# A change to a kernel

A Trainium2 kernel in raw Bass. Each change is traced through the code before it is run; then its result is given, and at the end why.

## The inputs

From the reference program:

~~~python
D_MODEL = 2048
BATCH = 1
SEQ = 256
DEPTH = 1
MIX_WIDTH = D_MODEL // 2
N_BRANCHES = 3
EPS = 1e-6
CHUNK = 128
GM_WIDTH = MIX_WIDTH
GM_GROUP_CH = 128
GM_GROUPS = GM_WIDTH // GM_GROUP_CH
S5_WIDTH = MIX_WIDTH
S5_GROUP_CH = 16
S5_GROUPS = S5_WIDTH // S5_GROUP_CH
S5_STATE = 64
DT_MIN = 1e-3
DT_MAX = 1e-1
SB_WIDTH = MIX_WIDTH
SB_HEAD_DIM = 128
SB_HEADS = SB_WIDTH // SB_HEAD_DIM
SB_BLOCK = 128
PROJ_COLS = 2 * GM_WIDTH + S5_WIDTH + 3 * SB_WIDTH + N_BRANCHES * D_MODEL
D_FF = 4 * D_MODEL
CHUNK_2 = 64
D_A = 768
K_A = 31
POOL_WINDOWS = (2, 4, 8, 16)
N_POOL_GROUPS = 4
POOL_GROUP = 128
D_B = N_POOL_GROUPS * POOL_GROUP
D_C = 768
K_C = 3
D_IN = 2 * D_A + D_B + 3 * D_C
N_BRANCH = 3
D_FF_2 = 4 * D_MODEL
_first_inputs = second_inputs
_narrow_inputs = second_inputs
_drawn_inputs = setup_inputs
def setup_inputs(seed=0):
    out = dict(first_inputs(seed))
    for name, value in second_inputs(seed + 1).items():
        if name != "x":
            out[name + "_2"] = value
    return out
def setup_inputs(seed=0):
    import zlib
    import numpy as np
    out = dict(_drawn_inputs(seed))
    spreads = {}
    factors = {'gm_norm_g': 3.339,
     's5_lambda_re': 64.0,
     's5_lambda_im': 30.184,
     's5_log_dt': 30.168,
     's5_b_re': 42.136,
     's5_b_im': 42.216,
     's5_c_re': 41.984,
     's5_c_im': 41.72,
     's5_b_glu': 29.852}
    for name, (base, spread) in spreads.items():
        noise = np.random.default_rng([zlib.crc32(name.encode()), seed]).standard_normal(out[name].shape)
        drawn = base * np.exp(spread * noise) if base else spread * noise
        out[name] = __import__('jax').numpy.asarray(drawn.astype(out[name].dtype))
    for name, factor in factors.items():
        out[name] = (out[name] * factor).astype(out[name].dtype)
    return out
~~~

## The kernel

This version passes the check below. Parts that the changes do not touch are left out, as marked.

~~~python
from contextlib import ExitStack
import numpy as np
import concourse.bass as bass
from concourse import mybir
F32 = mybir.dt.float32
F32R = mybir.dt.float32r
ALU = mybir.AluOpType
ACT = mybir.ActivationFunctionType
P = 128
D = 2048
L = 256
EPS = 1e-6
# ... lines 13 to 19 left out
NVEC = 118
V_N1, V_N2, V_MIX, V_MLP, V_GB, V_LG, V_LB, V_DB, V_PS, V_FIN, V_SD = 0, 16, 32, 48, 64, 72, 78, 84, 90, 94, 110
# ... lines 22 to 35 left out
def build(nc, a, out):
    ctx = ExitStack()
    def sem(name):
        return ctx.enter_context(nc.semaphore(name))
    def sb(name, shape, dt=F32, to=ctx):
        n = int(np.prod(shape[1:]))
        whole = -(-n // 32) * 32
        t = to.enter_context(nc.sbuf_tensor(name, [P, whole], dt))
        names = "abc"[:len(shape) - 1]
        return t[:, 0:n].rearrange(f"p ({' '.join(names)}) -> p {' '.join(names)}", **dict(zip(names, shape[1:])))
# ... lines 46 to 106 left out
    def last(*name):
        return UE[B[name]]
# ... lines 109 to 111 left out
    raw = [sem(f"raw{i}_landed") for i in range(NRAW)]
    hi, lo, mm = sem("unit_hi"), sem("unit_lo"), sem("unit_matmul")
    acc = [sem(f"acc{i}_evicted") for i in range(2)]
    full = [sem(f"tb{i}_full") for i in range(4)]
    free = [sem(f"tb{i}_free") for i in range(4)]
    ld = {n: sem("ld_" + n) for n in ("vec", "s5p", "cst", "s5b", "s5bt", "gmg", "gw", "s5c", "dw", "bgl", "x", "fg", "bglu2", "pm",
                                      "wgrp", "fg2")}
    ld_xt = [sem(f"ld_xt{k}") for k in range(8)]
    ld_x0 = [sem(f"ld_x0_{k}") for k in range(8)]
# ... lines 121 to 127 stand in the diff
    gx_done, powers, c_done, ws_done = sem("gain_x2"), sem("s5_powers"), sem("s5_c"), sem("gm_tril")
    ca_done, ab_done = sem("s5_ca"), sem("s5_ab")
    scan, ug_done = sem("s5_scan"), sem("s5_gelu")
    vn_done, sig, mgv = sem("gm_v_norm"), sem("gate_sigmoid"), sem("merged")
# ... lines 132 to 139 stand in the diff
    pool_hi = sem("pool_hi")
    x5_done, y_out, y_out_a = sem("final_gain"), sem("final_out"), sem("final_out_scalar")
    X = sb("X", [P, 2, D])
    XTH, XTL = sb("XTH", [P, 16, L], F32R), sb("XTL", [P, 16, L], F32R)
# ... lines 144 to 147 left out
    BS = sb("BS", [P, 2, 1024], to=pre)
    ABT = sb("ABT", [P, 2, 8, P], to=pre)
    pre.close()
    YAH, YAL = sb("YAH", [P, 8, L], F32R), sb("YAL", [P, 8, L], F32R)
    CST = sb("CST", [P, 5 * P])
    VEC = sb("VEC", [P, NVEC])
# ... lines 154 to 162 left out
    TB = [ctx.enter_context(nc.psum_tensor(f"TB{i}", [P, 512], F32)) for i in range(4)]
# ... lines 164 to 175 left out
    gain_x2 = stat(16)
# ... lines 177 to 212 left out
    CTV, CAV = ([t[:, i, :].rearrange("p (j c) -> p j c", c=32) for i in range(2)] for t in (CT, CA_))
    m1 = ExitStack()
# ... lines 215 to 221 stand in the diff
    MG = sb("MG", [P, 2, D], to=two)
    ZA = MG[:, :, :].rearrange("p a n -> p (a n)")[:, 0:3072].rearrange("p (a n) -> p a n", a=2)
    ZB = MG[:, :, :].rearrange("p a n -> p (a n)")[:, 3072:4096].rearrange("p (a n) -> p a n", a=2)
    ZCb = sb("ZCb", [P, 2 * 2304], to=two)
    ZC = ZCb[:, :].rearrange("p (a n) -> p a n", a=2)
    SG2 = ZCb[:, 0:2 * D].rearrange("p (a n) -> p a n", a=2)
    UA = sb("UA", [P, 6, 30 + L], to=two)
# ... lines 229 to 234 left out
    WG = sb("WG", [P, 4, P], to=two)
    WGC = sb("WGC", [P, 6, L], to=two)
    two.close()
    BG = VT[:, :, :].rearrange("p a n -> p (a n)")
    FG = ZCb[:, 0:D]
    m2 = ExitStack()
# ... lines 241 to 247 stand in the diff
    def banks(task, n, of):
        for i in range(n):
            b = of[i % len(of)]
            used[b] += 1
            TBU[task, i] = (b, used[b])
    banks("ab", 4, (0, 1, 2, 3))
# ... lines 254 to 258 left out
    banks("gm1", 4, (2, 3))
    for n in range(4):
        banks(("y", n), 1, (n,))
    banks("glu", 4, (0, 1, 2, 3))
    banks("at_t", 8, (0, 1, 2, 3))
    for hg in range(2):
# ... lines 265 to 290 stand in the diff
    at("x_norm", 10, 5)
    at("s5_mat", 14, 8)
# ... lines 293 to 324 left out
    for g, c in GATES:
        shut = 1 if c == 3 else 2
        at_front(("gate", g), last(g, c) + shut)
        at_front(("sigm", g), last(g, c) + shut + 1)
    for br in ("ba", "bc", "bb", "b2b", "b2c", "b2a"):
        for c in range(4):
# ... lines 331 to 353 stand in the diff
        at(("ev", "za"), max(last("za", c), last("o1", 7, 3) + 11))
    at(("ev", "za"), 560)
# ... lines 356 to 375 left out
    def evicted(e, *name):
        b = B[name]
        e.wait_ge(acc[b % 2], b // 2 + 1)
    def multiplied(e, *name):
        e.wait_ge(mm, last(*name) + 1)
    def filled(e, *use):
        b, n = TBU[use]
        e.wait_ge(full[b], n)
        return TB[b]
    def emptied(e, *use):
        b, n = TBU[use]
        e.wait_ge(free[b], n)
    def freed(ins, *use):
# ... lines 389 to 394 stand in the diff
            stream(u, lambda: [next(live[t], None) for t in before[u] if t in live])
            for t in behind[u]:
# ... lines 397 to 400 left out
    def _(e):
        e.dma_start(VEC[:, :], a["vecs"]).then_inc(ld["vec"], 16)
# ... lines 403 to 413 left out
        for u in range(NU):
            if u < len(early):
                dst, src, landed = early[u]
                e.dma_start(dst, src).then_inc(landed, 16)
            for n, (g, c) in enumerate(GATES):
                if u == first(g, c) + 6:
                    if n >= 2:
                        evicted(e, *GATES[n - 2])
# ... lines 422 to 424 left out
            if u == 132:
                for k in range(4):
# ... lines 427 to 434 stand in the diff
                e.dma_start(FG, row(a["final_g"], D)).then_inc(ld["fg"], 16)
                e.dma_start(BG, row(a["b_glu_2"][0], 1536)).then_inc(ld["bglu2"], 16)
# ... lines 437 to 455 stand in the diff
                e.wait_ge(lo, u - NRAW + 1)
            e.dma_start(RAW[u % NRAW][:, :, 0:n], w[2 * i * P:(2 * i + 2) * P, c0:c0 + n].rearrange("(t p) n -> p t n", p=P)
                        ).then_inc(raw[u % NRAW], 16)
        for c in range(2):
            for half in range(2):
# ... lines 461 to 464 left out
                e.dma_start(o[half, :, 1024 * c:1024 * c + 1024], X[:, half, 1024 * c:1024 * c + 1024]).then_inc(stored, 16)
        e.wait_ge(stored, 64)
    @blk.tensor
    def _(e):
        def bank(*use):
            b, n = TBU[use]
            if n > 1:
                e.wait_ge(free[b], n - 1)
            return TB[b], full[b]
        def transposes(t, src, n=2):
            for m in range(n):
                for half in range(2):
                    ins = e.transpose(t[:, m * L + half * P:m * L + half * P + P], src(m, half), IDENT)
            return ins
        def operands(b, i):
# ... lines 480 to 485 left out
            if kind == "b2b" and name[1] == 0:
                emptied(e, "wg", i)
            if kind in ("glu", "bb", "b2c", "b2a") and name[1] == 0:
                e.wait_ge(put_lo, PUT0[{"glu": "gt", "bb": "yb", "b2c": "yc2", "b2a": "ya2"}[kind]] + i + 1)
            if kind in ("ba", "glu", "bc", "bb", "b2b", "b2c", "b2a"):
# ... lines 491 to 504 stand in the diff
            if u == NU:
                return
# ... lines 507 to 509 left out
            xh, xl = operands(b, i)
# ... lines 511 to 521 left out
        def ut():
# ... lines 523 to 525 left out
            for k in range(4):
                t, done = bank("ut", k)
                transposes(t, lambda m, half: XIN[:, half, (2 * k + m) * P:(2 * k + m) * P + P]).then_inc(done, 1)
            yield
        def ab():
            e.wait_ge(ab_done, 2)
            e.wait_ge(ld["cst"], 16)
            for k in range(4):
                t, done = bank("ab", k)
# ... lines 535 to 537 left out
                ins.then_inc(done, 1)
                if k % 2:
                    yield
        def s5_bu(r):
# ... lines 542 to 546 left out
            to = [bank(("bu", r), i) for i in range(4)]
            for qq in range(2):
                q = 2 * r + qq
                for ri in range(2):
                    for k in range(2):
                        for i in range(4):
# ... lines 553 to 555 left out
                            if qq and ri and k:
                                ins.then_inc(to[i][1], 1)
            yield
        def k0():
            e.wait_ge(c_done, 6)
            t, done = bank("k0", 0)
# ... lines 562 to 567 left out
            ins.then_inc(done, 1)
            yield
        def s5_y(n):
# ... lines 571 to 574 left out
            t, done = bank(("y", n), 0)
# ... lines 576 to 593 left out
            ins.then_inc(done, 1)
            yield
        def gm(c):
            for half in range(2):
# ... lines 598 to 600 left out
                t, done = bank(f"gm{c}", half)
# ... lines 602 to 604 left out
                ins.then_inc(done, 1)
                yield
            for k in range(2):
                if k == 0:
                    emptied(e, f"gm{c}", 1)
                t, done = bank(f"gm{c}", 2 + k)
                transposes(t, lambda m, half: UG[c][:, half, (2 * k + m) * P:(2 * k + m) * P + P]).then_inc(done, 1)
                yield
        def glu_gate():
            for k in range(4):
                if k == 0:
                    e.wait_ge(glu_sig, 2)
                t, done = bank("glu", k)
                transposes(t, lambda m, half: SG[:, half, (2 * k + m) * P:(2 * k + m) * P + P]).then_inc(done, 1)
                yield
        def at_turn():
            for n in range(8):
                src, h = 1024 * (n // 4), 2 * (n % 4)
# ... lines 623 to 625 left out
                t, done = bank("at_t", n)
                transposes(t, lambda m, half: QKV[:, half, src + (h + m) * P:src + (h + m) * P + P]).then_inc(done, 1)
                yield
        def at_scores(hg):
            emptied(e, "at_t", 7)
            for hh in range(4):
                h = 4 * hg + hh
                t, done = bank(("at_z", hg), hh)
                e.matmul(t[:, 0:L], KT[:, h, 0:P], QT[:, h, :], start=True, stop=True)
                e.matmul(t[:, L:HW], KT[:, h, P:L], QT[:, h, P:L], start=True, stop=True).then_inc(done, 1)
            yield
        def at_after(hg):
            e.wait_ge(at_k, 2 * hg + 2)
            for hh in range(4):
                sp = SPb[:, hh * HW:hh * HW + HW]
                t, done = bank(("at_c", hg), hh)
# ... lines 642 to 644 left out
                e.matmul(t[:, L:HW], TRI, sp[:, L:HW], start=True, stop=True).then_inc(done, 1)
            yield
        def at_out(hg):
            e.wait_ge(at_e, hg + 1)
            for hp in range(2):
                t, done = bank(("at_o", hg), hp)
                for m in range(2):
# ... lines 652 to 655 left out
                    e.matmul(t[:, m * L + P:m * L + L], QKV[:, 0, vc:vc + P], w[:, P:L], start=True, stop=False)
# ... lines 657 to 675 stand in the diff
                    ready()
                t, done = bank(task, k)
                transposes(t, lambda m, half: src[:, half, (2 * k + m) * P:(2 * k + m) * P + P]).then_inc(done, 1)
                yield
        def conv_back():
            e.wait_ge(ca_tap, 31 * 6)
            for half in range(2):
                for q, (c0, n) in enumerate(((0, 4), (4, 2))):
                    t, done = bank("ca", 2 * half + q)
                    for m in range(n):
                        ins = e.transpose(t[:, m * P:m * P + P], CA[:, c0 + m, half * P:half * P + P], IDENT)
                    ins.then_inc(done, 1)
                yield
        def pool_means():
            evicted(e, "zb", 0)
            e.wait_ge(ld["pm"], 16)
            for g in range(0, 4, 2):
                t, done = bank("pm", g // 2)
# ... lines 694 to 697 left out
                ins.then_inc(done, 1)
                yield
        def pool_groups():
# ... lines 701 to 703 left out
            for g in range(0, 4, 2):
                t, done = bank("wg", g // 2)
                for m in range(2):
                    ins = e.matmul(t[:, m * L:m * L + L], WG[:, g + m, :], PT[:, g + m, :], start=True, stop=True)
                ins.then_inc(done, 1)
                yield
        tasks = {"ab": ab, "ut": ut, "k0": k0, "gm0": lambda: gm(0), "gm1": lambda: gm(1), "glu_gate": glu_gate, "at_t": at_turn,
# ... lines 711 to 716 left out
        for n in range(4):
            tasks["bu", n] = lambda n=n: s5_bu(n)
            tasks["y", n] = lambda n=n: s5_y(n)
        for hg in range(2):
# ... lines 721 to 728 stand in the diff
        def cut(u):
# ... lines 730 to 734 left out
            e.activation(WH[u % NSPL][:, :, 0:n], RAW[u % NRAW][:, :, 0:n], ACT.Copy).then_inc(hi, 1)
# ... lines 736 to 754 left out
        def pair(t, n=2):
            return t[:, 0:n * L].rearrange("p (m t) -> p m t", m=n)
        def x_split():
            e.wait_ge(ld["vec"], 16)
            for s in range(8):
                e.wait_ge(ld_xt[s], 16)
                for k in (2 * s, 2 * s + 1):
                    e.activation(XTH[:, k, :], XST[:, k, :], ACT.Copy, scale=VEC[:, V_N1 + k:V_N1 + k + 1]).then_inc(x_hi, 1)
# ... lines 763 to 838 left out
        def gm_turn(c):
            yield
            yield
            for k in range(2):
                t = filled(e, f"gm{c}", 2 + k)
                kk = 4 * c + 2 * k
                e.activation(YAH[:, kk:kk + 2, :], pair(t), ACT.Copy).then_inc(ya_hi, 1)
                yield
        def place(task, src, n):
            for k in range(0, n, 2):
                e.activation(YAH[:, k:k + 2, :], src[:, k:k + 2, :], ACT.Copy).then_inc(put_hi, 1)
# ... lines 850 to 878 left out
        def at_soft(hg):
# ... lines 880 to 883 left out
            e.activation(SPb, SPb, ACT.Exp, scale=-1.0).then_inc(at_s, 1)
# ... lines 885 to 891 left out
        def at_out(hg):
            if hg == 0:
                multiplied(e, "glu", 1)
            for hp in range(2):
                t = filled(e, ("at_o", hg), hp)
                k = 4 * hg + 2 * hp
                e.activation(YAH[:, k:k + 2, :], pair(t), ACT.Copy).then_inc(ya_hi, 1)
# ... lines 899 to 903 left out
        def sigmoid(g, SGx):
            cs = [c for h, c in GATES if h == g]
            for c in cs:
                evicted(e, g, c)
# ... lines 908 to 926 stand in the diff
                evicted(e, w, c)
                squares(X, r, c)
# ... lines 929 to 932 left out
        def hidden_out(tag, r):
            for j in range(8):
                for b in range(2):
                    hb, bl = HB[tag][b], B["h" + tag, j, b]
# ... lines 937 to 961 stand in the diff
                yield
            for c in range(4):
                evicted(e, "o" + tag, 7, c)
                squares(X, r, c)
# ... lines 966 to 1004 left out
        def zc_out():
            e.wait_ge(xf_done, 2)
            for c in range(5):
# ... lines 1008 to 1011 left out
                for half in range(2):
                    ins = e.activation(ZC[:, half, 512 * c:512 * c + n], ACC[:, 2 * (b % 2) + half, 0:n], ACT.Copy,
                                       scale=R23[:, half:half + 1])
# ... lines 1015 to 1041 left out
        def place_a():
            e.wait_ge(va_done, 3)
            multiplied(e, "b2c", 3)
            yield from place("ya2", CA, 6)
        tasks = {"x_split": x_split, "x_norm": x_norm, "s5_par": s5_par, "ab": ab, "ut": ut, "k0": k0, "v_norm": v_norm, "s5_gelu": s5_gelu, "gt": gt,
                 ("ev", "s5in"): lambda: scaled_out("s5in", 2, lambda half, c: XIN[:, half, 512 * c:512 * c + 512], ACT.Copy, R_X0),
# ... lines 1048 to 1058 stand in the diff
                 ("ev", "h1"): lambda: hidden_out("1", R_1), ("ev", "h2"): lambda: hidden_out("2", R_4),
                 ("ev", "o1"): lambda: o_squares("1", R_2), ("ev", "o2"): lambda: o_squares("2", R_5),
# ... lines 1061 to 1064 left out
        def qkv_out():
            for n in range(4):
                emptied(e, ("y", n), 0)
            yield from scaled_out("qkv", 6, lambda half, c: QKV[:, half, 512 * c:512 * c + 512], ACT.Copy, R_X0)
        for n in range(4):
            tasks["bu", n] = lambda n=n: s5_bu(n)
        for hg in range(2):
            for name, make in (("at_z", at_scores), ("at_s", at_soft), ("at_e", at_exp), ("at_o", at_out)):
# ... lines 1073 to 1080 stand in the diff
        e.wait_ge(rooted, rooted_at(R_5))
        e.wait_ge(x5_done, 4)
        e.activation(X[:, 1, 0:1024], X[:, 1, 0:1024], ACT.Copy, scale=RS[R_5][:, 1:2]).then_inc(y_out_a, 1)
    @blk.vector
    def _(e):
        def cut(u):
# ... lines 1087 to 1090 left out
            e.tensor_tensor(l, r, h, ALU.subtract).then_inc(lo, 1)
# ... lines 1092 to 1099 left out
        def root_sum(r):
            e.wait_ge(squared, SQUARED[r])
            e.tensor_reduce(TOT[r], SUMS[r], mybir.AxisListType.X, ALU.add).then_inc(rooted, 1)
# ... lines 1103 to 1107 left out
        def pair(t, n=2):
            return t[:, 0:n * L].rearrange("p (m t) -> p m t", m=n)
        def x_split():
            for k in range(16):
                e.wait_ge(x_hi, k + 1)
                e.scalar_tensor_tensor(out=XTL[:, k, :], in0=XST[:, k, :], scalar=VEC[:, V_N1 + k:V_N1 + k + 1], in1=XTH[:, k, :],
                                       op0=ALU.mult, op1=ALU.subtract).then_inc(x_lo, 1)
# ... lines 1115 to 1183 left out
        def s5_mat():
# ... lines 1185 to 1217 left out
            br, bi = (BS[:, k, :].rearrange("p (j c) -> p j c", c=32) for k in range(2))
# ... lines 1219 to 1304 left out
        def s5_y(n):
            t = filled(e, ("y", n), 0)
            for m in range(2):
                q = 2 * n + m
                for k in range(2):
                    u = UT[:, q, :].rearrange("p (c i k) -> p k c i", i=8, k=2)[:, k]
                    y = t[:, m * L + k * P:m * L + k * P + P].rearrange("p (i c) -> p c i", i=8)
                    ins = e.scalar_tensor_tensor(out=u, in0=u, scalar=VEC[:, V_SD + q:V_SD + q + 1], in1=y, op0=ALU.mult, op1=ALU.add)
# ... lines 1313 to 1324 left out
        def gm(c):
            evicted(e, "u", c)
            for half in range(2):
                t = filled(e, f"gm{c}", half)
                for g in range(4):
                    ug = UG[c][:, half, g * P:g * P + P]
                    ins = e.scalar_tensor_tensor(out=ug, in0=t[:, g * P:g * P + P], scalar=VEC[:, V_GB + 4 * c + g:V_GB + 4 * c + g + 1],
# ... lines 1332 to 1334 left out
            for k in range(2):
                kk = 4 * c + 2 * k
                low_part(YAL[:, kk:kk + 2, :], YAH[:, kk:kk + 2, :], ya_hi, YA0[f"gm{c}"] + k + 1, f"gm{c}", 2 + k)
                yield
        def low_part(dst, h, copied, n, *use):
            t = TB[TBU[use][0]]
            e.wait_ge(copied, n)
            freed(e.tensor_tensor(dst, pair(t), h, ALU.subtract), *use)
        def place(task, src, n):
            for k in range(0, n, 2):
                e.wait_ge(put_hi, PUT0[task] + k // 2 + 1)
                e.tensor_tensor(YAL[:, k:k + 2, :], src[:, k:k + 2, :], YAH[:, k:k + 2, :], ALU.subtract).then_inc(put_lo, 1)
                yield
        def glu_out():
            e.wait_ge(ld["bgl"], 16)
            for c in range(2):
                b = B["glu", c]
                multiplied(e, "glu", c)
                for half in range(2):
                    ins = e.tensor_tensor(SG[:, half, 512 * c:512 * c + 512], ACC[:, 2 * (b % 2) + half, :],
# ... lines 1355 to 1387 left out
        def gate_out(g, SGx, rs):
            for c in [c for h, c in GATES if h == g]:
# ... lines 1390 to 1398 left out
                if g == "g2a":
                    e.wait_ge(mgv, 8 + c + 1)
                e.wait_ge(ld_gb[n % 2], 16 * (n // 2 + 1))
                multiplied(e, g, c)
                for half in range(2):
                    ins = e.scalar_tensor_tensor(out=SGx[:, half, 512 * c:512 * c + 512], in0=ACC[:, 2 * (b % 2) + half, :],
# ... lines 1405 to 1420 left out
        def branch_next(br, g, SGx, M, merged):
            for c in range(4):
                b, cs = B[br, c], slice(512 * c, 512 * c + 512)
                e.wait_ge(sig, GN[g, c] + 1)
                multiplied(e, br, c)
                e.tensor_tensor(SGx[:, :, cs], ACC[:, 2 * (b % 2):2 * (b % 2) + 2, :], SGx[:, :, cs], ALU.mult
                                ).then_inc(acc[b % 2], 1)
                evicted(e, br, c)
                if merged % 8:
# ... lines 1430 to 1447 stand in the diff
            multiplied(e, *name)
            e.tensor_tensor(xv, xv, ACC[:, 2 * (b % 2):2 * (b % 2) + 2, :], ALU.add).then_inc(acc[b % 2], 1)
        def res_out(w):
            if w == "wo1":
# ... lines 1452 to 1459 left out
        def o_out(tag):
            for j in range(8):
                for c in range(4):
                    residual(("o" + tag, j, c), c)
                    if tag == "2" and j == 7 and c < 2:
                        e.wait_ge(squared, SQUARED[R_4] + 2 * c + 2)
                        evicted(e, "o2", 7, c)
                        if c == 0:
                            e.wait_ge(ld["fg2"], 16)
                        cs = slice(512 * c, 512 * c + 512)
# ... lines 1470 to 1502 stand in the diff
            yield
            for _ in range(4):
# ... lines 1505 to 1510 left out
        def za_out():
            e.wait_ge(ld["bglu2"], 16)
            e.wait_ge(r23_done, 1)
            for c in range(3):
                b = B["za", c]
                multiplied(e, "za", c)
                for half in range(2):
                    ins = e.scalar_tensor_tensor(out=ZA[:, half, 512 * c:512 * c + 512], in0=ACC[:, 2 * (b % 2) + half, :],
# ... lines 1519 to 1602 left out
        def pool_groups():
            for n in range(2):
                e.wait_ge(pool_hi, 2 * n + 2)
                t = TB[TBU["wg", n][0]]
                for m in range(2):
                    g = 2 * n + m
                    ins = e.scalar_tensor_tensor(out=YAL[:, g, :], in0=t[:, m * L:m * L + L], scalar=VEC[:, V_PS + g:V_PS + g + 1],
# ... lines 1610 to 1612 left out
        tasks = {"x_split": x_split, "x_norm": x_norm, "s5_par": s5_par, "s5_mat": s5_mat, "s5_out": s5_out, "scan": s5_scan, "v_norm": v_norm,
                 "gm0": lambda: gm(0), "gm1": lambda: gm(1), "gt": lambda: place("gt", UT, 8), ("ev", "glu"): glu_out,
                 "glu_gate": glu_gate, "yb": lambda: place("yb", UT, 8),
                 ("branch", "ba"): lambda: branch_first("ba", "ga", SGA, X),
                 ("branch", "bc"): lambda: branch_next("bc", "gc", SG, X, 0),
                 ("branch", "bb"): lambda: branch_next("bb", "gb", SGA, X, 4),
# ... lines 1619 to 1627 stand in the diff
                 "block1_end": block1_end, ("ev", "za"): za_out, ("ev", "zc"): zc_out, "cc": conv_c_out, "taps": taps, "ln": norm, "lg": gain_back, "taps_c": taps_c,
                 "wg": pool_groups, "place_c": lambda: place("yc2", GBT, 6), "place_a": lambda: place("ya2", CA, 6)}
        for n in range(4):
            tasks["y", n] = lambda n=n: s5_y(n)
        for hg in range(2):
            for name, make in (("at_s", at_soft), ("at_c", at_weights), ("at_o", at_out)):
                tasks[name, hg] = lambda hg=hg, make=make: make(hg)
# ... lines 1635 to 1643 stand in the diff
        e.wait_ge(rooted, rooted_at(R_5))
        e.wait_ge(x5_done, 4)
        r5 = RS[R_5]
        e.tensor_scalar(X[:, 0, 0:1024], X[:, 0, 0:1024], r5[:, 0:1], None, ALU.mult, ALU.bypass).then_inc(y_out, 1)
        for half in range(2):
# ... lines 1649 to 1652 left out
    def _(e):
        def stream(u, front):
            front()
        def gm_tril():
            e.wait_ge(ld["gw"], 32)
            e.affine_select(out=WS, in_=WS, compare_op=ALU.is_ge, fill=0.0, base=0, pattern=[[0, 8], [1, P]],
                            channel_multiplier=-1).then_inc(ws_done, 1)
            yield
        def pad():
            multiplied(e, "o1", 7, 3)
            e.memset(UA[:, :, 0:30], 0.0).then_inc(pads, 1)
            e.memset(PC[:, :, 0:2], 0.0).then_inc(pads, 1)
            yield
        tasks = {"gm_tril": gm_tril, "block1_end": pad}
        run(e, stream, tasks)
# ... lines 1668 to 1713 left out
~~~

## The check

Each version is built for the chip and then run in the instruction-level simulator with its race detector on. The run must end, and the outputs must be finite and agree with the reference within bounds. A version can fail by a data race, a semaphore race, a deadlock, NaN or inf, wrong values, a read of memory that it has not written, or a refusal by the build. The simulator fills memory that was never written with NaN and refuses most reads of bytes that still belong to an earlier tile.

## Change 1, to the kernel above

~~~diff
--- before.py
+++ after.py
@@ -121,7 +121,7 @@
     ld_gb = [sem(f"ld_gate_bias{i}") for i in range(2)]
     stored = sem("stored")
     x_hi, x_lo = sem("x_hi"), sem("x_lo")
-    tx_hi, ya_hi, yb_hi = sem("xt_hi"), sem("ya_hi"), sem("yb_hi")
+    ya_hi = sem("ya_hi")
     put_hi, put_lo = sem("placed_hi"), sem("placed_lo")
     squared, rooted, root_sqrt = sem("squared"), sem("root_vector"), sem("root_sqrt")
     par_v, par_a = sem("s5_par_vector"), sem("s5_par_scalar")
@@ -132,8 +132,8 @@
     glu_sig = sem("glu_sigmoid")
     at_s, at_m, at_k, at_e = sem("at_soft"), sem("at_softplus"), sem("at_mask"), sem("at_exp")
     hid, xf_done, r23_done = sem("hidden_squared"), sem("block1_final"), sem("block2_rms")
-    hid_turned, hid_hi, hid_lo = sem("hidden_turned"), sem("hidden_hi"), sem("hidden_lo")
-    ld_hid = sem("ld_hidden")
+    turned, turn_hi, turn_lo = sem("turned"), sem("turned_hi"), sem("turned_lo")
+    moved = [sem(f"turned_moved{i}") for i in range(2)]
     za_sig, ua_prod, pads = sem("glu2_sigmoid"), sem("glu2_product"), sem("pads")
     ca_tap, bn, bn_sqrt, ln_done, lg_sig, va_done = (sem("ca_" + n) for n in ("tap", "stats", "sqrt", "norm", "sigmoid", "silu"))
     zc_prod, cc_tap, vc_done = sem("cc_product"), sem("cc_tap"), sem("cc_out")
@@ -215,7 +215,8 @@
     YB, HB, XB, HT, YT = {}, {}, {}, {}, {}
     YB["1"] = sb("YBH1", [P, 8, L], F32R, m1), sb("YBL1", [P, 8, L], F32R, m1)
     HB["1"] = [sb(f"HB{i}1", [P, 2, 512], F32, m1) for i in range(2)]
-    HT["1"], YT["1"] = sb("HT1", [P, 2, 4, P], F32, m1), sb("YT1", [P, 8, P], F32, m1)
+    HT["1"] = [sb(f"HT{i}1", [P, 4, 2, P], F32, m1) for i in range(2)]
+    YT["1"] = [sb(f"YT{i}1", [P, 8, P], F32, m1) for i in range(2)]
     XB["1"] = sb("XBH1", [P, 16, L], F32R, m1), sb("XBL1", [P, 16, L], F32R, m1)
     m1.close()
     two = ExitStack()
@@ -241,7 +242,8 @@
     FG2 = sb("FG2", [P, D], F32, m2)
     YB["2"] = sb("YBH2", [P, 8, L], F32R, m2), sb("YBL2", [P, 8, L], F32R, m2)
     HB["2"] = [sb(f"HB{i}2", [P, 2, 512], F32, m2) for i in range(2)]
-    HT["2"], YT["2"] = sb("HT2", [P, 2, 4, P], F32, m2), sb("YT2", [P, 8, P], F32, m2)
+    HT["2"] = [sb(f"HT{i}2", [P, 4, 2, P], F32, m2) for i in range(2)]
+    YT["2"] = [sb(f"YT{i}2", [P, 8, P], F32, m2) for i in range(2)]
     XB["2"] = sb("XBH2", [P, 16, L], F32R, m2), sb("XBL2", [P, 16, L], F32R, m2)
     m2.close()
     TBU, used = {}, [0] * 4
@@ -265,26 +267,33 @@
         banks(("at_z", hg), 4, (0, 1, 2, 3))
         banks(("at_c", hg), 4, (0, 1, 2, 3))
         banks(("at_o", hg), 2, (0, 1))
-    for task in ("m1", "x1"):
-        banks(task, 8, (0, 1, 2, 3))
-    banks("x2", 8, (0, 1, 2, 3))
     banks("ua", 3, (0, 1))
     for task, n in (("gbt", 3), ("pc", 3), ("pm", 2), ("wg", 2)):
         banks(task, n, (2, 3))
     banks("ca", 4, (0, 1))
     banks("lg", 3, (0, 1))
-    for task in ("m2", "x3"):
-        banks(task, 8, (0, 1, 2, 3))
     YA0 = {"gm0": 0, "gm1": 2, ("at_o", 0): 4, ("at_o", 1): 6}
-    HN = {(tag, j, b): 16 * n + 2 * j + b for n, tag in enumerate("12") for j in range(8) for b in range(2)}
-    TX0 = {"m1": 0, "x1": 8, "x2": 16, "m2": 24, "x3": 32}
+    TURNS = []
+    for tag, br in (("1", "bb"), ("2", "b2a")):
+        TURNS += [("m" + tag, c) for c in range(4)]
+        TURNS += [("x1" if tag == "1" else "x3", c) for c in range(4)]
+        TURNS += [("h" + tag, j, b) for j in range(8) for b in range(2)]
+        TURNS += [("x2", c) for c in range(4) if tag == "1"]
+    TN = {name: n for n, name in enumerate(TURNS)}
+    TBUF = [("1" if n < TN["m2", 0] else "2", n % 2) for n in range(len(TURNS))]
+    TURNED_AT = {}
     PUT0 = {"gt": 0, "yb": 4, "yc2": 8, "ya2": 11}
     before, behind = [[] for _ in range(NU + 1)], [[] for _ in range(NU + 1)]
+    HN = {(tag, j, b): 16 * n + 2 * j + b for n, tag in enumerate("12") for j in range(8) for b in range(2)}
     def at(task, unit, steps=1, pace=1.0):
         for i in range(steps):
             behind[unit + int(i / pace)].append(task)
     def at_front(task, unit):
         before[unit].append(task)
+    def turn_at(name, unit, split):
+        at("turn", unit)
+        TURNED_AT[name] = unit
+        at("split", unit + split)
     at_front("x_split", 0)
     at("x_split", 0, 7)
     at("s5_par", 7, 3)
@@ -331,23 +340,22 @@
             at_front(("branch", br), last(br, c) + (1 if (br, c) in (("bb", 3), ("b2a", 3)) else 2))
     for tag, br, w in (("m1", "bb", "wo1"), ("m2", "b2a", "wo2")):
         for c in range(4):
-            at(("turn", tag), last(br, c) + 3, 2)
+            turn_at(("m" + tag[1], c), last(br, c) + (1 if c == 3 else 2), 3 if c == 3 else 5)
         for c in range(4):
             at(("res", w), last(w, c))
     for tag, w in (("x1", "wo1"), ("x3", "wo2")):
         for c in range(4):
-            at(("turn", tag), last(w, c) + 2, 2)
+            turn_at((tag, c), last(w, c), 3 if c == 3 else 5)
         at(("root", tag), last(w, 3))
     for tag in ("1", "2"):
         for j in range(8):
             for b in range(2):
                 at(("ev", "h" + tag), last("h" + tag, j, b))
-                at(("hid_turn", tag), last("h" + tag, j, b) + 1)
-                at(("hid_split", tag), last("h" + tag, j, b) + 8)
+                turn_at(("h" + tag, j, b), last("h" + tag, j, b) + 1, 9)
             for c in range(4):
                 at(("ev", "o" + tag), last("o" + tag, j, c))
     for c in range(4):
-        at(("turn", "x2"), last("o1", 7, c) + 2, 2)
+        turn_at(("x2", c), last("o1", 7, c), 3 if c == 3 else 5)
     at(("root", "x2"), last("o1", 7, 3))
     at("block1_end", last("o1", 7, 3) + 4, 6)
     for c in range(3):
@@ -389,6 +397,13 @@
         ins.then_inc(free[TBU[use][0]], 1)
     def by_tokens(y):
         return y.rearrange("p k (t i) -> p t k i", t=8)
+    GAIN = {"x1": VEC[:, V_N2:V_N2 + 16], "x2": gain_x2, "x3": VEC[:, V_MLP:V_MLP + 16]}
+    TURN_TO = {"m1": (XTH, XTL), "x1": XB["1"], "x2": (XTH, XTL), "m2": (XTH, XTL), "x3": XB["2"]}
+    def turn_to(task, at_):
+        if task[0] == "h":
+            j, b = at_
+            return [y[:, 4 * b:4 * b + 4, :] for y in (YB[task[1]] if j % 2 else (YAH, YAL))]
+        return [x[:, 4 * at_[0]:4 * at_[0] + 4, :] for x in TURN_TO[task]]
     def run(e, stream, tasks):
         live = {name: make() for name, make in tasks.items()}
         for u in range(NU + 1):
@@ -427,8 +442,7 @@
                     emptied(e, ("y", k), 0)
                 e.dma_start(BGL[:, :], row(a["s5_b_glu"][0], 1024)).then_inc(ld["bgl"], 16)
             if u == first("wo1", 0) + 10:
-                filled(e, "m1", 6)
-                filled(e, "m1", 7)
+                e.wait_ge(turned, TN["m1", 3] + 1)
                 e.dma_start(X[:, :, :], x0).then_inc(ld["x"], 16)
             if u == first("za", 0) + 6:
                 multiplied(e, "o1", 7, 3)
@@ -437,19 +451,18 @@
                 e.dma_start(PM[:, :, :, :], a["pmat"]).then_inc(ld["pm"], 16)
                 e.dma_start(WG[:, :, :], a["w_pool_grp_2"][0].rearrange("g c d -> c g d")).then_inc(ld["wgrp"], 16)
             if u == first("h2", 0, 0) + 10:
-                filled(e, "m2", 7)
+                e.wait_ge(turned, TN["m2", 3] + 1)
                 e.wait_ge(mgv, 16)
                 e.dma_start(FG2[:, :], row(a["g_final_2"], D)).then_inc(ld["fg2"], 16)
-            for tag, j, q in HN:
-                if u == last("h" + tag, j, q) + 9:
-                    hn = HN[tag, j, q]
-                    e.wait_ge(hid_turned, hn + 1)
-                    if hn > 0:
-                        e.wait_ge(hid_lo, hn)
+            for tn, name in enumerate(TURNS):
+                if u == TURNED_AT[name] + 8:
+                    e.wait_ge(turned, tn + 1)
+                    if tn >= 2:
+                        e.wait_ge(turn_lo, 2 * tn - 2)
+                    tag, q = TBUF[tn]
                     for t in range(4):
-                        for g in range(4):
-                            e.dma_start(YT[tag][32 * g:32 * g + 32, :, :].rearrange("p (h t) n -> p h t n", h=2)[:, :, t, :],
-                                        HT[tag][32 * t:32 * t + 32, :, g, :]).then_inc(ld_hid, 16)
+                        e.dma_start(YT[tag][q].rearrange("p (h t) n -> p h t n", h=2)[:, :, t, :],
+                                    HT[tag][q][32 * t:32 * t + 32, :, :, :]).then_inc(moved[q], 16)
             b, i = units[u]
             w, nk, c0, n = plan[b]
             if u >= NRAW:
@@ -491,14 +504,14 @@
                 return YAH, YAL
             if kind in ("o1", "o2"):
                 j, tag = name[1], kind[1]
-                if name[2] == 0 and i % 2 == 0:
-                    e.wait_ge(hid_lo, HN[tag, j, i // 2] + 1)
+                if name[2] == 0:
+                    e.wait_ge(turn_lo, 2 * TN["h" + tag, j, i // 2] + i % 2 + 1)
                 return YB[tag] if j % 2 else (YAH, YAL)
             if b == 0:
                 e.wait_ge(x_lo, 2 * i + 2)
             for block_, task in ((("wo1", 0), "m1"), (("h1", 0, 0), "x1"), (("za", 0), "x2"), (("wo2", 0), "m2"), (("h2", 0, 0), "x3")):
                 if name == block_:
-                    emptied(e, task, i)
+                    e.wait_ge(turn_lo, 2 * TN[task, i // 2] + i % 2 + 1)
             return XB[kind[1]] if kind in ("h1", "h2") else (XTH, XTL)
         def stream(u, front):
             front()
@@ -657,19 +670,6 @@
                     ins = e.matmul(t[:, m * L + P:m * L + L], QKV[:, 1, vc:vc + P], w[:, L:HW], start=False, stop=True)
                 ins.then_inc(done, 1)
             yield
-        def turn(task, src):
-            for n in range(8):
-                c, k = n // 2, 2 * (n % 2)
-                if n % 2 == 0:
-                    if task == "m1":
-                        e.wait_ge(mgv, 4 + c + 1)
-                    elif task == "m2":
-                        e.wait_ge(mgv, 12 + c + 1)
-                    else:
-                        evicted(e, *{"x1": ("wo1", c), "x2": ("o1", 7, c), "x3": ("wo2", c)}[task])
-                t, done = bank(task, n)
-                transposes(t, lambda m, half: src[:, half, 512 * c + (k + m) * P:512 * c + (k + m) * P + P]).then_inc(done, 1)
-                yield
         def plain_turn(task, src, ready):
             for k in range(3):
                 if k == 0:
@@ -721,8 +721,6 @@
             tasks["at_z", hg] = lambda hg=hg: at_scores(hg)
             tasks["at_c", hg] = lambda hg=hg: at_after(hg)
             tasks["at_o", hg] = lambda hg=hg: at_out(hg)
-        for task, src in (("m1", X), ("x1", X), ("x2", X), ("m2", MG), ("x3", X)):
-            tasks["turn", task] = lambda task=task, src=src: turn(task, src)
         run(e, stream, tasks)
     @blk.scalar
     def _(e):
@@ -908,19 +906,33 @@
                 sg = SGx[:, :, 512 * c:512 * c + 512]
                 e.activation(sg, sg, ACT.Sigmoid).then_inc(sig, 1)
                 yield
-        def turn(task, ready, gain, to=XTH):
-            for n in range(8):
-                if n == 0:
-                    ready()
+        def split():
+            for tn, (task, *at_) in enumerate(TURNS):
+                tag, q = TBUF[tn]
+                src = YT[tag][q].rearrange("p t (k i) -> p t k i", k=4)
+                if task[0] == "h":
+                    j, b = at_
+                    if j >= 2:
+                        multiplied(e, "o" + task[1], j - 2, 3)
+                    elif j == 0:
+                        multiplied(e, *{"1": ("bb", 3), "2": ("b2a", 3)}[task[1]])
+                elif at_[0] == 0:
+                    if task in ("x1", "x3"):
+                        e.wait_ge(mgv, {"x1": 8, "x3": 16}[task])
+                    else:
+                        multiplied(e, *{"m1": ("gb", 3), "x2": ("wo1", 3), "m2": ("g2a", 3)}[task])
                     if task == "x2":
                         e.wait_ge(gx_done, 1)
-                t = filled(e, task, n)
-                if gain is None:
-                    e.activation(to[:, 2 * n:2 * n + 2, :], pair(t), ACT.Copy).then_inc(tx_hi, 1)
+                e.wait_ge(moved[q], 64 * (tn // 2 + 1))
+                if task in GAIN:
+                    for k in range(4):
+                        kk = 4 * at_[0] + k
+                        ins = e.activation(TURN_TO[task][0][:, kk, :].rearrange("p (t i) -> p t i", t=8), src[:, :, k, :], ACT.Copy,
+                                           scale=GAIN[task][:, kk:kk + 1])
+                        if k % 2:
+                            ins.then_inc(turn_hi, 1)
                 else:
-                    for m in range(2):
-                        ins = e.activation(to[:, 2 * n + m, :], t[:, m * L:m * L + L], ACT.Copy, scale=gain[:, 2 * n + m:2 * n + m + 1])
-                    ins.then_inc(tx_hi, 1)
+                    e.activation(by_tokens(turn_to(task, at_)[0]), src, ACT.Copy).then_inc(turn_hi, 2)
                 yield
         def res_squares(w, r):
             for c in range(4):
@@ -937,25 +949,13 @@
                     if j + b == 0:
                         e.wait_ge(rooted, rooted_at(r))
                     if j > 0:
-                        e.wait_ge(hid_turned, HN[tag, j - 1, b] + 1)
+                        e.wait_ge(turned, TN["h" + tag, j - 1, b] + 1)
                     multiplied(e, "h" + tag, j, b)
                     for half in range(2):
                         ins = e.activation(hb[:, half, :], ACC[:, 2 * (bl % 2) + half, :], ACT.Relu, scale=RS[r][:, half:half + 1])
                     ins.then_inc(acc[bl % 2], 1)
                     evicted(e, "h" + tag, j, b)
                     e.activation(hb[:, :, :], hb[:, :, :], ACT.Square).then_inc(hid, 1)
-                    yield
-        def hidden_split(tag):
-            for j in range(8):
-                for b in range(2):
-                    hn, yh = HN[tag, j, b], YB[tag][0] if j % 2 else YAH
-                    if j >= 2:
-                        multiplied(e, "o" + tag, j - 2, 3)
-                    elif j == 0:
-                        multiplied(e, *{"1": ("bb", 3), "2": ("b2a", 3)}[tag])
-                    e.wait_ge(ld_hid, 256 * (hn + 1))
-                    e.activation(by_tokens(yh[:, 4 * b:4 * b + 4, :]), YT[tag].rearrange("p t (k i) -> p t k i", k=4),
-                                 ACT.Copy).then_inc(hid_hi, 1)
                     yield
         def o_squares(tag, r):
             for n in range(28):
@@ -1048,11 +1048,7 @@
                  ("ev", "v"): v_out, ("ev", "u"): u_out,
                  ("ev", "qkv"): lambda: qkv_out(), ("ev", "glu"): glu_out,
                  "gm0": lambda: gm_turn(0), "gm1": lambda: gm_turn(1), "at_t": at_turn, "yb": yb,
-                 ("turn", "m1"): lambda: turn("m1", lambda: multiplied(e, "gb", 3), None),
-                 ("turn", "x1"): lambda: turn("x1", lambda: e.wait_ge(mgv, 8), VEC[:, V_N2:V_N2 + 16], XB["1"][0]),
-                 ("turn", "x2"): lambda: turn("x2", lambda: multiplied(e, "wo1", 3), gain_x2),
-                 ("turn", "m2"): lambda: turn("m2", lambda: multiplied(e, "g2a", 3), None),
-                 ("turn", "x3"): lambda: turn("x3", lambda: e.wait_ge(mgv, 16), VEC[:, V_MLP:V_MLP + 16], XB["2"][0]),
+                 "split": split,
                  ("res", "wo1"): lambda: res_squares("wo1", R_1), ("res", "wo2"): lambda: res_squares("wo2", R_4),
                  ("root", "x1"): lambda: root_after(R_1), ("root", "x2"): lambda: root_after(R_2),
                  ("root", "x3"): lambda: root_after(R_4),
@@ -1073,8 +1069,6 @@
                 tasks[name, hg] = lambda hg=hg, make=make: make(hg)
         for g, SGx in (("ga", SGA), ("gb", SGA), ("gc", SG), ("g2b", SG2), ("g2c", SG2), ("g2a", SG2)):
             tasks["sigm", g] = lambda g=g, SGx=SGx: sigmoid(g, SGx)
-        for tag in ("1", "2"):
-            tasks["hid_split", tag] = lambda tag=tag: hidden_split(tag)
         run(e, stream, tasks)
         e.wait_ge(rooted, 3 * R_5 + 2)
         e.activation(TOT[R_5], TOT[R_5], ACT.Sqrt).then_inc(root_sqrt, 1)
@@ -1430,18 +1424,44 @@
                     e.wait_ge(mgv, merged - 4 + c + 1)
                 e.tensor_tensor(M[:, :, cs], M[:, :, cs], SGx[:, :, cs], ALU.add).then_inc(mgv, 1)
                 yield
-        def turn(task, gain, to=(XTH, XTL)):
-            for n in range(8):
-                if gain is None:
-                    low_part(to[1][:, 2 * n:2 * n + 2, :], to[0][:, 2 * n:2 * n + 2, :], tx_hi, TX0[task] + n + 1, task, n)
+        def turn():
+            for tn, (task, *at_) in enumerate(TURNS):
+                tag, q = TBUF[tn]
+                if task[0] == "h":
+                    j, b = at_
+                    e.wait_ge(hid, HN[task[1], j, b] + 1)
+                    src = HB[task[1]][b]
                 else:
-                    t = TB[TBU[task, n][0]]
-                    e.wait_ge(tx_hi, TX0[task] + n + 1)
-                    for m in range(2):
-                        k = 2 * n + m
-                        ins = e.scalar_tensor_tensor(out=to[1][:, k, :], in0=t[:, m * L:m * L + L], scalar=gain[:, k:k + 1],
-                                                     in1=to[0][:, k, :], op0=ALU.mult, op1=ALU.subtract)
-                    freed(ins, task, n)
+                    c = at_[0]
+                    src = (MG if task == "m2" else X)[:, :, 512 * c:512 * c + 512]
+                    if task[0] == "m":
+                        e.wait_ge(mgv, {"m1": 4, "m2": 12}[task] + c + 1)
+                    else:
+                        evicted(e, *{"x1": ("wo1", c), "x2": ("o1", 7, c), "x3": ("wo2", c)}[task])
+                if tn >= 2:
+                    e.wait_ge(moved[q], 64 * (tn // 2))
+                for half in range(2):
+                    ins = e.transpose(HT[tag][q][:, :, half, :].rearrange("p g (k i) -> p k g i", k=4),
+                                      src[:, half, :].rearrange("p (k j g) -> p k g j", k=4, g=4))
+                ins.then_inc(turned, 1)
+                yield
+        def split():
+            for tn, (task, *at_) in enumerate(TURNS):
+                tag, q = TBUF[tn]
+                src = YT[tag][q].rearrange("p t (k i) -> p t k i", k=4)
+                if task in GAIN:
+                    for k in range(4):
+                        kk = 4 * at_[0] + k
+                        xh, xl = (x[:, kk, :].rearrange("p (t i) -> p t i", t=8) for x in TURN_TO[task])
+                        e.wait_ge(turn_hi, 2 * tn + k // 2 + 1)
+                        ins = e.scalar_tensor_tensor(out=xl, in0=src[:, :, k, :], scalar=GAIN[task][:, kk:kk + 1], in1=xh,
+                                                     op0=ALU.mult, op1=ALU.subtract)
+                        if k % 2:
+                            ins.then_inc(turn_lo, 1)
+                else:
+                    yh, yl = turn_to(task, at_)
+                    e.wait_ge(turn_hi, 2 * tn + 2)
+                    e.tensor_tensor(by_tokens(yl), src, by_tokens(yh), ALU.subtract).then_inc(turn_lo, 2)
                 yield
         def residual(name, c):
             b, xv = B[name], X[:, :, 512 * c:512 * c + 512]
@@ -1470,33 +1490,10 @@
                         for half in range(2):
                             e.tensor_tensor(X[:, half, cs], X[:, half, cs], FG2[:, cs], ALU.mult).then_inc(x5_done, 1)
                     yield
-        def hidden_turn(tag):
-            for j in range(8):
-                for b in range(2):
-                    hn = HN[tag, j, b]
-                    e.wait_ge(hid, hn + 1)
-                    if hn > 0:
-                        e.wait_ge(ld_hid, 256 * hn)
-                    for half in range(2):
-                        ins = e.transpose(HT[tag][:, half, :, :].rearrange("p g (k i) -> p k g i", k=4),
-                                          HB[tag][b][:, half, :].rearrange("p (k g i) -> p k g i", k=4, g=4))
-                    ins.then_inc(hid_turned, 1)
-                    yield
-        def hidden_split(tag):
-            for j in range(8):
-                for b in range(2):
-                    hn = HN[tag, j, b]
-                    yh, yl = YB[tag] if j % 2 else (YAH, YAL)
-                    s = slice(4 * b, 4 * b + 4)
-                    e.wait_ge(hid_hi, hn + 1)
-                    e.tensor_tensor(by_tokens(yl[:, s, :]), YT[tag].rearrange("p t (k i) -> p t k i", k=4), by_tokens(yh[:, s, :]),
-                                    ALU.subtract).then_inc(hid_lo, 1)
-                    yield
         def block1_end():
             e.wait_ge(ld["fg"], 16)
             e.wait_ge(rooted, rooted_at(R_2))
-            filled(e, "x2", 6)
-            filled(e, "x2", 7)
+            e.wait_ge(turned, TN["x2", 3] + 1)
             for half in range(2):
                 e.scalar_tensor_tensor(out=X[:, half, :], in0=X[:, half, :], scalar=RS[R_2][:, half:half + 1], in1=FG,
                                        op0=ALU.mult, op1=ALU.mult).then_inc(xf_done, 1)
@@ -1619,9 +1616,7 @@
                  ("branch", "b2b"): lambda: branch_first("b2b", "g2b", SG2, MG),
                  ("branch", "b2c"): lambda: branch_next("b2c", "g2c", SG2, MG, 8),
                  ("branch", "b2a"): lambda: branch_next("b2a", "g2a", SG2, MG, 12),
-                 ("turn", "m1"): lambda: turn("m1", None), ("turn", "x1"): lambda: turn("x1", VEC[:, V_N2:V_N2 + 16], XB["1"]),
-                 ("turn", "x2"): lambda: turn("x2", gain_x2), ("turn", "m2"): lambda: turn("m2", None),
-                 ("turn", "x3"): lambda: turn("x3", VEC[:, V_MLP:V_MLP + 16], XB["2"]),
+                 "turn": turn, "split": split,
                  ("res", "wo1"): lambda: res_out("wo1"), ("res", "wo2"): lambda: res_out("wo2"),
                  ("root", "x1"): lambda: root_after(R_1), ("root", "x2"): lambda: root_after(R_2), ("root", "x3"): lambda: root_after(R_4),
                  ("ev", "o1"): lambda: o_out("1"), ("ev", "o2"): lambda: o_out("2"),
@@ -1635,9 +1630,6 @@
         for g, SGx, rs in (("ga", SGA, RS[R_X0]), ("gb", SGA, RS[R_X0]), ("gc", SG, RS[R_X0]), ("g2b", SG2, R23), ("g2c", SG2, R23),
                            ("g2a", SG2, R23)):
             tasks["gate", g] = lambda g=g, SGx=SGx, rs=rs: gate_out(g, SGx, rs)
-        for tag in ("1", "2"):
-            tasks["hid_split", tag] = lambda tag=tag: hidden_split(tag)
-            tasks["hid_turn", tag] = lambda tag=tag: hidden_turn(tag)
         run(e, stream, tasks)
         root_sum(R_5)
         root_end(R_5)
~~~

### Trace

1. Hunks in order.
   - Semaphores: `tx_hi`, `yb_hi`, `hid_*` and `ld_hid` go; `turned`, `turn_hi`, `turn_lo` and `moved[0..1]` come.
   - m1 and m2 buffers: `HT[tag]` and `YT[tag]` become two buffers each; HT's shape becomes [P,4,2,P].
   - Banks: the m1, x1, x2, m2 and x3 tasks lose their TB banks. `TURNS`, `TN`, `TBUF`, `turn_at` arrive.
   - Schedule: all turns go through `"turn"` and `"split"`.
   - Helpers: `GAIN`, `TURN_TO`, `turn_to`.
   - Sync queue: X reload, FG2 load and the YT moves wait on `turned`, `turn_lo`.
   - TensorE: operands wait on `turn_lo`; its `turn` is removed.
   - ScalarE: `split` replaces `turn` and `hidden_split`; `hidden_out` waits on `turned`.
   - VectorE: `turn` and `split` replace four tasks; `block1_end` waits on `turned`.

2. Is the new layout right? VectorE reads `"p (k j g) -> p k g j"` with k=4, g=4, so j=32 and channel = 128k+4j+g. Each 32x32 block goes to HT[32t+j, g, half, 32k+i]. The DMA reads HT[32t:32t+32] in order (j, g, half, n) and writes YT partition p in order (p, half, n). The destination is [128,2,128] and the source [32,4,2,128], 32768 elements each. So p=4j+g and the channel is 128k+p, which is what XTH[:, k, :] wants. The YT column is (h t, k i), and `by_tokens` maps token 32t+i the same way. The block size matches the 32x32 block transpose the Trainium skill describes for VectorE. The mapping is consistent.

3. Can `moved[q]` be met by the wrong DMAs? Each turn issues 4 DMAs of 16, thus 64. Turn 0: `split` waits moved[0] >= 64. Turn 2: sync first waits turn_lo >= 2, so split 0 has finished before its DMAs are issued; then moved[0] >= 128. Turn 51, q=1: 64*26=1664. One turn's four DMAs per semaphore are in flight, and the wait is for all of them. This agrees with the Trainium skill's DMA page, where only the full count means that the data landed.

4. Is HT reused too early? Turn 2 waits moved[0] >= 64, which is turn 0's move finished. Turn 28 = ("m2",0) waits moved[0] >= 896, that is 14 moves of tag 1 on q=0; 28/2=14. The counts agree. `hidden_out` with j>0 overwrites HB[b] after `turned` covers turn (j-1,b). That closes.

5. Are the `turn_lo` counts right? A gained turn gives two increments of 1 (k=1, k=3), the others one of 2. After turn tn the total is 2*tn+2. For TensorE with i=0 and i=1 of o1: 2*TN+1 and 2*TN+2, both met by the +2. For `("za",0)` with i=7: 2*TN["x2",3]+2 = 56, TN being 27. That is the end of x2.

6. What do the grown buffers do to the stack of aliases? After `m1.close()` comes `two = ExitStack()`, and `MG` is its first buffer, so `two` begins where m1 began. In bytes per partition from that base, m1 before the change: YBH1 0, YBL1 8192, HB 16384 to 24576, HT1 24576 to 28672, YT1 28672 to 32768, XBH1 from 32768.
   After the change: HT1[0] 24576, HT1[1] 28672, YT1[0] 32768 to 36864, YT1[1] 36864 to 40960, XBH1 from 40960.
   `two`: MG 2*2048*4 = 16384 (0 to 16384); ZCb 4608*4 = 18432 (16384 to 34816); UA 6*286=1716 elements, padded to 1728, 6912 bytes (34816 to 41728).
   So UA now lies over the upper half of YT1[0] and all of YT1[1]. Before the change it lay over XBH1, whose last readers were the h1 matmuls.

7. Who writes UA while YT1 is still in use? GpSimd's `pad` does `multiplied(e, "o1", 7, 3)` and then `e.memset(UA[:, :, 0:30], 0.0)`. The memset covers 120 bytes at 34816+1144a: 34816 and 35960 (in YT1[0]); 37104, 38248, 39392 and 40536 (in YT1[1]).
   YT1's last users are turns x2, tn 24 to 27. Turn 27 on VectorE does `evicted(e, "o1", 7, 3)`, which itself follows that same matmul. Then come `turned` = 28, the DMA into YT1[1], the ScalarE read after moved[1] >= 896, and the VectorE read. All of it is after the point that releases the memset.

8. Does any wait order the two? `pad` waits only on `mm`; its own stream only calls `front()`, and the `gm_tril` task waits on `ld["gw"]`. The unit given by `at("block1_end", last("o1", 7, 3) + 4, 6)` only places code in GpSimd's program and gives no cross-engine wait. In the other direction, the sync queue's move for turn 27 waits `turned` and `turn_lo` >= 52, neither raised by GpSimd. ScalarE and VectorE `split` wait `moved` and `turn_hi`. None waits on `pads`. The DMA write of YT1[1] and the memset therefore overlap in bytes with nothing between them; the same holds for YT1[0] at turn 26. The Trainium skill's overview calls unsynchronised access to one memory by independent engines a real hazard. If the memset comes between the move and a read, zeros also enter the split.

9. The rest of `two` over m1. FG is ZCb[:, 0:D], bytes 16384 to 24576, over HB1 only; it is loaded after o1's last matmul, whose operands followed the last hidden turn. ZC is written after xf_done, which follows `turned` of x2,3, and on ScalarE also after its za/zc matmuls, which need turn_lo of x2. That closes over HT1 and YT1[0].

10. m2: FG2 0 to 8192, YB2 to 24576, HB2 to 32768, HT2 to 40960, YT2 to 49152. HT2 lies over UA's end of `two`, used before b2a. The buffers between UA and WG are on left-out lines, so their overlap cannot be settled. Growth is 8 KiB in each stack; the total space cannot be formed from the printed lines.

11. Weighing: the counts and layout hold, no cycle of waits appears, and the new operands look legal. The memset of UA against the moves of turns 26 and 27 into YT1 and the reads of YT1 that follow them is unordered on every schedule, so a race detector is expected to report it. Wrong values would only be a possible consequence. The forecast is a data race.

Verdict before the run: it fails with a data race (chance of passing: 5 in 100).

### Result

The version failed with a data race.

~~~text
RaceCondition: Single-core race (core 0)
WRITE(UA) without proper synchronization with prior op WRITE(YT01) that updates turned_moved0 to 848, but this WRITE only waited on turned_moved0 >= 832. The prior op is SDMA packets on HWDGE queue of SP (qSPDynamicHW) engines 0,1,2,3,4,5,6,7,8,9,10,11,12,13,14,15 (#688 on engine 0).
Prior Instruction I-1344 :  SP DMACopy wait:S[turned_lo]>=50 out=[dt.float32@YT01_set:[[1024, 128], [512, 2], [1, 128]]] in=[dt.float32@HT01_set:[[1024, 32], [128, 8], [1, 128]]] queue=qSPDynamicHW mode=Copy oob_is_err=True cce_op=AluOpType.bypass single_packet=False ant_dge_precooked=False  update:S[turned_moved0]+=16
Current Instruction I-24705 :  PL Memset wait:S[unit_matmul]>=536 out=[dt.float32@UA_set:[[1728, 128], [286, 6], [1, 30]]] mode=Const constant=0  update:S[pads]++1
~~~

## Trying a fix

Step 8 found this. Turn 26's first move raises `turned_moved0` to 848 (13*64+16); `pad`'s memset of `UA`, through `unit_matmul` >= 536, is ordered after only 832. `pad` must wait for `turn_lo` 56, after x2's last read of `YT1`. No second slip shows in print.

~~~diff
--- before.py
+++ after.py
@@ -1652,5 +1652,5 @@
             yield
         def pad():
-            multiplied(e, "o1", 7, 3)
+            e.wait_ge(turn_lo, 2 * TN["x2", 3] + 2)
             e.memset(UA[:, :, 0:30], 0.0).then_inc(pads, 1)
             e.memset(PC[:, :, 0:2], 0.0).then_inc(pads, 1)
~~~

Count 56 comes from VectorE after its last `YT1` read, hence after ScalarE's reads and all the x2 moves. Turn 27 also waits for `evicted(e, "o1", 7, 3)`, so the old matmul order is kept. No printed step of x2 waits on `pads`, so no cycle is expected. The later `two` and `m2` overlaps, which the first message may have hidden, remain the main risk, since some lie on left-out lines. Chance of passing: 82 in 100.

The patched version passed the check.

The run confirms that the patched version passes the simulator's check; it was not run on a chip. The patch cures the fault and keeps the whole change. Both memsets in `pad` now start only after x2's splits. Whether the `PC` memset needs that wait cannot be told, since the place of `PC` is on left-out lines.

## Why change 1 failed

A first write into reused space must come after the last use of the bytes underneath. Before the change `UA` lay over `XBH1`, last read by the h1 matmuls, so `multiplied(e, "o1", 7, 3)` sufficed. The second `HT1` and `YT1` buffers put `YT1` under `UA`, and the x2 turns, which had gone through the `TB` banks, now go through `YT1`, so its last use is no longer ordered before that matmul. A chip would be at risk too: zeros written between a move and the split's reads would enter the split, or a late DMA would overwrite the pads.

The trace in hindsight. The forecast was right. Steps 6 to 8 decided it: the byte map put `UA` over `YT1`, and `pad` was found to wait on `mm` alone. The pair in the message is step 8's "the same holds for YT1[0] at turn 26"; the turn 27 pair that it put first is not in the message, though the repair's wait covers both. Step 1 miscounts: on VectorE `turn` and `split` replace three generators (`turn`, `hidden_turn` and `hidden_split`), which made nine tasks, not four; nothing rests on it. Step 10 places `HT2` over "UA's end"; by its own bytes, 32768 to 40960, it lies over the end of `ZCb` and all of `UA` but the last 768 bytes, which `YT2` covers. Step 10 also left open the buffers between `UA` and `WG` against m2, because they are on left-out lines; the patched version passes the check, so that and the space doubt are settled for the simulator.

To carry over. When a buffer grows, moves or gets a later use in a stack whose space a later stack reuses, recompute which later buffers lie over the buffers of that stack, and check that each first write, a memset on another engine included, is ordered after the last use of the bytes now underneath.
